# A change to a kernel

A Trainium2 kernel in Tile. Each change is traced through the code before it is run; then its result is given, and at the end why.

## The inputs

From the reference program:

~~~python
D_MODEL = 1024
BATCH = 1
SEQ = 512
DEPTH = 1
GRID_W = 64
CTX_LEN = 256
EPS = 1e-6
N_MOD = 6
HG_HEADS = 8
HG_DK = 128
HG_DV = 128
HG_WIDTH = HG_HEADS * HG_DK
HG_CHUNK = 32
CONV_WIDTH = D_MODEL
CONV_K = 3
N_HEADS = 16
N_KV_HEADS = 4
HEAD_DIM = 64
GQA_GROUP = N_HEADS // N_KV_HEADS
ATTN_WIDTH = N_HEADS * HEAD_DIM
KV_WIDTH = N_KV_HEADS * HEAD_DIM
Q_BLOCK = 128
ROPE_THETA = 10000.0
ATTN_SCALE = HEAD_DIM ** -0.5
N_BRANCHES = 3
IN_SPLITS = (HG_WIDTH,) * 5 + (CONV_WIDTH,) * 3 + (ATTN_WIDTH, KV_WIDTH, KV_WIDTH) + (D_MODEL,) * N_BRANCHES
IN_WIDTH = 5 * HG_WIDTH + 3 * CONV_WIDTH + ATTN_WIDTH + 2 * KV_WIDTH + N_BRANCHES * D_MODEL
N_EXPERTS = 16
EXPERT_FF = 1024
CAPACITY_FACTOR = 2
CHUNK = 64
MIX_WIDTH = D_MODEL
POOL_WIDTH = MIX_WIDTH // 2
POOL_WINDOWS = (2, 4, 8, 16)
POOL_GROUPS = len(POOL_WINDOWS)
POOL_GROUP_DIM = POOL_WIDTH // POOL_GROUPS
DN_WIDTH = MIX_WIDTH - POOL_WIDTH
DN_HEADS = 4
DN_HEAD_DIM = DN_WIDTH // DN_HEADS
CONV_K_2 = 4
def setup_inputs(seed=0):
    out = dict(first_inputs(seed))
    for name, value in second_inputs(seed + 1).items():
        if name != "x":
            out[name + "_2"] = value
    return out
def setup_inputs(seed=0):
    import zlib
    import numpy as np
    out = dict(_drawn_inputs(seed))
    spreads = {}
    factors = {'ctx': 6.029,
     'c_ctx': 2.868,
     'hg_norm_g': 4.095,
     'q_norm_g': 8.0,
     'k_norm_g': 8.0,
     'dt_bias_2': 64.0,
     'dn_out_norm_g_2': 4.206,
     'norm_xattn_g_2': 8.0,
     'mem_norm_g_2': 8.0,
     'a_log_2': 8.0,
     'norm_mlp_g_2': 6.505}
    for name, (base, spread) in spreads.items():
        noise = np.random.default_rng([zlib.crc32(name.encode()), seed]).standard_normal(out[name].shape)
        drawn = base * np.exp(spread * noise) if base else spread * noise
        out[name] = jnp.asarray(drawn.astype(out[name].dtype))
    for name, factor in factors.items():
        out[name] = (out[name] * factor).astype(out[name].dtype)
    return out
~~~

## The kernel

This version passes the check below. Parts that the changes do not touch are left out, as marked.

~~~python
import numpy as np
import concourse.bass as bass
import concourse.tile as tile
from concourse import mybir
FT = mybir.dt.float32
FR = mybir.dt.float32r
U8 = mybir.dt.uint8
AF = mybir.ActivationFunctionType
OP = mybir.AluOpType
AX = mybir.AxisListType
PSUM = bass.MemoryType.PSUM
D = 1024
KK = 8
S = 512
C = 256
T = S + C
EPS = 1e-6
PRIO = 200
FILLQ = (8,) * 8 + (0, 0)
NO = 1
LATE = 6
QD = 2
KEYS = 3
MODS = ((8, 11), (11, 14), (14, 17), (17, 24))
MU = 2
MG = 2
SOL = ((0, 8, 5, 1), (2, 9, 7, 3), (4, 6, 10, 11))
XB = 1
RB = 1
XQ = 1
VS = 0
HQ, HF, HB, HI, HG = 0, 1024, 2048, 3072, 4096
P5, P6, P7 = 5120, 6144, 7168
AQ, AK, AV = 8192, 9216, 9472
GATES = (9728, 10752, 11776)
# ... lines 36 to 62 left out
class Net:
    def __init__(self, tc, I, out, dbg=None):
        self.tc, self.nc, self.I, self.out, self.dbg = tc, tc.nc, I, out, dbg or {}
        self.ahead, self.loaded, self.neven, self.nodd = [], {}, 0, 0
    def dump(self, name, src):
        if name in self.dbg:
            self.nc.gpsimd.dma_start(self.dbg[name], src)
    def wload(self, src, c0, n=256, k0=0):
        w = self.wp.tile([128, KK, 256], FT, name="raw", tag="raw", bufs=3)
        self.nc.sync.dma_start(w[:, :, :n], src.rearrange("(kk p) n -> p kk n", p=128)[:, k0:k0 + KK, c0:c0 + n])
        if self.ahead:
            a = self.ahead.pop(0)
            self.loaded[a] = self.eload(*a)
        return w
    def wload2(self, src, c0, c1):
        w = self.wp.tile([128, KK, 256], FT, name="raw", tag="raw", bufs=3)
        v = src.rearrange("(kk p) n -> p kk n", p=128)
        self.nc.sync.dma_start(w[:, :, :128], v[:, :, c0:c0 + 128])
        self.nc.sync.dma_start(w[:, :, 128:], v[:, :, c1:c1 + 128])
        return w
    def wsplit(self, raw, n=256):
        nc = self.nc
        wh = self.wp.tile([128, KK, 256], FR, name="wh", tag="wh", bufs=2)
        wl = self.wp.tile([128, KK, 256], FR, name="wl", tag="wl", bufs=2)
        with self.tc.high_priority(offset=PRIO):
            for a in (0, 4):
                nc.scalar.copy(wh[:, a:a + 4, :n], raw[:, a:a + 4, :n])
                nc.vector.tensor_sub(wl[:, a:a + 4, :n], raw[:, a:a + 4, :n], wh[:, a:a + 4, :n].bitcast(FT))
        return wh, wl
    def lin_f(self, *args, **kw):
        for _ in self.lin_steps(*args, **kw):
            pass
    def lin_steps(self, ps, w, c0, x, t0, n, m=128):
        (wh, wl), (xh, xl) = w, x
        for k in range(KK):
            a, b = wh[:, k, c0:c0 + m], wl[:, k, c0:c0 + m]
            xa, xb = xh[k][:, t0:t0 + n], xl[k][:, t0:t0 + n]
            self.nc.tensor.matmul(ps, a, xa, start=k == 0, stop=False)
            self.nc.tensor.matmul(ps, a, xb, start=False, stop=False)
            self.nc.tensor.matmul(ps, b, xa, start=False, stop=k == KK - 1)
            yield
    def lin_f2(self, w, x, halves=False):
        ps = [self.lin() for a in range(2)]
        for t0 in (0, 256) if halves else (0,):
            n = 256 if halves else S
            for a in range(2):
                self.lin_f(ps[a][:, t0:t0 + n], w, 128 * a, x, t0, n)
        return ps
    def lin_n(self, ps, w, c0, x, t0, n, start=True, stop=True):
        (wh, wl), (xh, xl) = w, x
        for k in range(KK):
            a, b = wh[:, k, c0:c0 + n], wl[:, k, c0:c0 + n]
            xa, xb = xh[k][:, t0:t0 + 128], xl[k][:, t0:t0 + 128]
            self.nc.tensor.matmul(ps, xa, a, start=start and k == 0, stop=False)
            self.nc.tensor.matmul(ps, xa, b, start=False, stop=False)
            self.nc.tensor.matmul(ps, xb, a, start=False, stop=stop and k == KK - 1)
    def lin(self, name="lin"):
        return self.pp.tile([128, 512], FT, name=name, tag="lin", bufs=self.nlin)
    def rstd(self, ss, n, dst):
        nc = self.nc
        nc.scalar.activation(dst, ss, AF.Ln, bias=self.eps, scale=1.0 / n)
        nc.scalar.activation(dst, dst, AF.Exp, scale=-0.5)
    def log_sigmoid(self, dst, z, tmp):
        nc = self.nc
        nc.scalar.activation(tmp, z, AF.Abs)
        nc.scalar.activation(tmp, tmp, AF.Exp, scale=-1.0)
        nc.scalar.activation(tmp, tmp, AF.Ln, bias=self.one[:tmp.shape[0]])
        nc.vector.scalar_tensor_tensor(dst, z, 0.0, tmp, op0=OP.min, op1=OP.subtract)
    def constants(self):
        nc, tc, I = self.nc, self.tc, self.I
        with tc.high_priority():
            nc.scalar.preload_act_table_set("natural_log_exp_and_others")
        self.cp = tc.alloc_tile_pool(name="consts", bufs=1, side="left")
        cp = self.cp
        self.pa = cp.tile([128, 112], FT, name="pa")
        nc.gpsimd.dma_start(self.pa, I["cols_a"])
        self.kc = cp.tile([128, 466], FT, name="kc")
        nc.gpsimd.dma_start(self.kc, I["kc"])
        self.lvm = cp.tile([128, 7, 128], U8, name="lvm")
        self.ident = self.kc[:, :128]
        self.identr = cp.tile([128, 128], FR, name="identr")
        nc.vector.tensor_copy(self.identr, self.ident)
        self.ones = cp.tile([128, 128], FT, name="ones")
        nc.vector.memset(self.ones, 1.0)
        self.one = self.ones[:, 0:1]
        self.epst = cp.tile([128, 1], FT, name="epst")
        nc.vector.memset(self.epst, EPS)
        self.eps = self.epst[:, 0:1]
        self.mhalf = cp.tile([128, 1], FT, name="mhalf")
        nc.vector.memset(self.mhalf, -0.5)
        self.qkg = cp.tile([128, 2, 64], FT, name="qkg")
        nc.gpsimd.dma_start(self.qkg.rearrange("p a b -> p (a b)"),
                            bass.AP(tensor=I["qkg"].tensor, offset=I["qkg"].offset, ap=[[0, 128], [1, 128]]))
        self.pc = cp.tile([128, 101], FT, name="pc")
        self.lnd = cp.tile([128, 1], FT, name="lnd")
        nc.vector.memset(self.lnd, float(-0.5 * np.log(128.0)))
        self.rope = self.kc[:, 130:386].rearrange("p (a t i) -> p a t i", a=2, t=4)
        self.mod = cp.tile([128, 48, 2], FT, name="mod")
        self.ab = cp.tile([128, 8, 8], FT, name="ab")
        self.a2 = cp.tile([128, 8], FT, name="a2")
        self.lg0 = cp.tile([128, 16], FT, name="lg0")
        self.ssq = cp.tile([128, 4, 4], FT, name="ssq")
        self.wp = tc.alloc_tile_pool(name="weights", bufs=1, side="left")
    def mask_u8(self, dst, src):
        p = self.tc.alloc_tile_pool(name="maskp", bufs=1, side="left", reuse_waits="tile")
        t = p.tile(list(dst.shape), FT, name="maskf")
        self.nc.gpsimd.dma_start(t, src)
        self.nc.vector.tensor_copy(dst, t)
        p.release()
    def mod_start(self):
        nc, cp = self.nc, self.cp
        cc = self.pa[:, PC:PC + 16]
        t = cp.tile([128, 16], FT, name="ct")
        s = cp.tile([128, 16], FT, name="cs")
        self.log_sigmoid(s, cc, t)
        nc.scalar.activation(s, s, AF.Exp)
        self.cst = cp.tile([128, KK, 32], FT, name="cst")
        nc.vector.memset(self.cst, 0.0)
        nc.vector.tensor_mul(self.cst[:, :, 0], s[:, :8], cc[:, :8])
        nc.vector.tensor_mul(self.cst[:, :, 1], s[:, 8:], cc[:, 8:])
    def mod_cols(self, gs):
        nc = self.nc
        for g in gs:
# ... lines 186 to 190 left out
            part = self.ap.tile([128, 256], FT, name="mpart", tag="mpart", bufs=2)
            nc.scalar.copy(part, ps[:, :256])
            pt = self.pp.tile([128, 2, 128], FT, name="mcols", tag="tp", bufs=2)
# ... lines 194 to 197 left out
            nc.vector.tensor_add(self.mod[:, j], self.mod[:, j],
                                 self.pa[:, PAB + 2 * g:PAB + 2 * g + 2, None].to_broadcast([128, 2, 2]))
    def pow_rstd(self, dst, ss, n, sub=None):
        nc = self.nc
        nc.vector.tensor_scalar(dst, ss, 1.0 / n, EPS, op0=OP.mult, op1=OP.add)
        nc.gpsimd.tensor_tensor(dst, dst, self.mhalf[:, :1].to_broadcast(list(dst.shape)), op=OP.pow)
    def norm_in(self):
        nc, I = self.nc, self.I
        sp = self.ap
        xn = []
        src = [I["ctx"][0, 128 * t:128 * t + 128] for t in range(2)] + [I["x"][0, 128 * t:128 * t + 128] for t in range(4)]
        for t in range(6):
            x = sp.tile([128, D], FT, name=f"xn{t}")
            nc.sync.dma_start(x, src[t])
            xn.append(x)
        ss = sp.tile([128, 8], FT, name="ss")
        sq = sp.tile([128, D], FT, name="sqj")
        for t in range(6):
            nc.scalar.activation(sq, xn[t], AF.Square, accum_out=ss[:, t:t + 1])
            if t % 2:
                self.pow_rstd(ss[:, t - 1:t + 1], ss[:, t - 1:t + 1], D)
# ... lines 219 to 221 left out
    def norm_in2(self, xn, ks):
        nc, sp = self.nc, self.ap
        one = self.ab
        a, b = ks[0], ks[-1] + 1
        for q in range(2):
            nc.vector.scalar_tensor_tensor(one[:, 2 * q, a:b], self.mod[:, 8 + a:8 + b, q], 1.0, self.pa[:, PN1 + a:PN1 + b],
                                           op0=OP.add, op1=OP.mult)
            nc.vector.tensor_copy(one[:, 2 * q + 1, a:b], self.mod[:, a:b, q])
        for k in ks:
            pl = self.pp.tile([128, 512], FT, name="plat", tag="lvl", bufs=2)
# ... lines 232 to 235 left out
            for ps, n, q, (hh, hl) in ((pc[:, :C], C, 2, self.hc), (pl, S, 0, self.hx)):
                f = sp.tile([128, S], FT, name="hf", bufs=4)[:, :n]
                if q:
                    nc.scalar.activation(f, ps, AF.Identity, scale=one[:, q, k:k + 1], bias=one[:, q + 1, k:k + 1])
                else:
                    nc.vector.tensor_scalar(f, ps, one[:, q, k:k + 1], one[:, q + 1, k:k + 1], op0=OP.mult, op1=OP.add)
                nc.scalar.copy(hh[k], f)
                nc.vector.tensor_sub(hl[k], f, hh[k].bitcast(FT))
    def hgrn(self):
        nc, sp, W = self.nc, self.ap, self.I["w_in"][0]
        for hd in range(8):
            if hd % 2 == 0:
                v = sp.tile([128, 6, 256], FT, name="v", bufs=2)
# ... lines 249 to 256 left out
            if hd % 2:
                self.mod_cols(range(*MODS[hd // 2]))
        self.dump("aT", self.aT)
    def hgrn_head(self, hd, v):
        nc, sp, W = self.nc, self.ap, self.I["w_in"][0]
        q = sp.tile([128, S], FT, name="q", bufs=2)
        g = sp.tile([128, S], FT, name="g", bufs=2)
        Qf = sp.tile([128, 2 * T + 128], FT, name="Q", bufs=2)
        z = Qf[:, :2 * T]
        Q = z.rearrange("p (d t) -> p d t", d=2)
        Ff = sp.tile([128, 2 * T + 2], FT, name="F", bufs=1)
        F = Ff[:, :2 * T]
        Rf = sp.tile([128, 2 * S + 128], FT, name="R", bufs=2)
        R = Rf[:, :2 * S].rearrange("p (d t) -> p d t", d=2)
        wa = self.wsplit(self.wload2(W, HQ + 128 * hd, HF + 128 * hd))
        wb = self.wsplit(self.wload2(W, HB + 128 * hd, HG + 128 * hd))
        def zlin(d, w, c0):
            ps = self.lin()
            self.lin_f(ps[:, :C], w, c0, self.hc, 0, C)
            nc.scalar.copy(Q[:, d, :C], ps[:, :C])
            ps = self.lin()
            self.lin_f(ps, w, c0, self.hx, 0, S)
            nc.scalar.copy(Q[:, d, C:], ps)
        zlin(0, wa, 128)
        zlin(1, wb, 0)
        ps = self.lin()
        self.lin_f(ps, wa, 0, self.hx, 0, S)
        nc.scalar.copy(q, ps)
        ps = self.lin()
# ... lines 286 to 289 left out
        if hd == 0:
            km = sp.tile([128, 896], FT, name="km", tag="SA")
            nc.gpsimd.dma_start(km, self.I["km"])
            nc.vector.tensor_copy(self.lvm.rearrange("p a b -> p (a b)"), km)
        nc.scalar.activation(F, F, AF.Exp)
        nc.scalar.activation(z, z, AF.Exp)
        nc.vector.tensor_mul(R, F.rearrange("p (d t) -> p d t", d=2)[:, ::-1, C:], q[:, None, :].to_broadcast([128, 2, S]))
        AT = sp.tile([128, 4, 128], FT, name="AT", bufs=2)
        ks = sp.tile([128, S], FT, name="ks", tag="ln", bufs=1)
        nc.vector.tensor_add(ks, Q[:, 0, C:], Q[:, 1, C:])
        ps = self.pp.tile([128, 4, 128], FT, name="dps", tag="lvl", bufs=2)
        for c in range(4):
            nc.tensor.matmul(ps[:, c], ks[:, 128 * c:128 * c + 128], q[:, 128 * c:128 * c + 128], start=True, stop=True)
        nc.scalar.copy(AT, ps)
        tot, L = Ff, T
        def zigzag(x, n, m):
            v = x[:, :2 * (n + m)].rearrange("p (h y) -> p h y", h=2)[:, :, :n]
            return v.rearrange("p h (b x) -> p b h x", x=2 * m)[:, :, :, :m]
        for lv in range(7):
            m = 1 << lv
            nb = T // (2 * m)
            ps = self.pp.tile([128, 4, 128], FT, name="lps", tag="lvl", bufs=2)
            X, Y = zigzag(Qf, T, m), zigzag(Rf, S, m)
            n4 = 64 // m
            Xc = sp.tile([128, 4, 128], FT, name="Xc", bufs=2)
            nc.scalar.copy(Xc.rearrange("p c i -> p (c i)").rearrange("p (b h x) -> p b h x", h=2, x=m), X[:, C // (2 * m):])
            for c in range(4):
                nc.tensor.matmul(ps[:, c].rearrange("p (b h x) -> p b h x", h=2, x=m), Xc[:, c], Y[:, c * n4:(c + 1) * n4],
                                 start=True, stop=True)
            tx = tot[:, 1:1 + 2 * (L - 1)].rearrange("p (h y) -> p h y", h=2)[:, :, ::2].rearrange("p h b -> p b h")
            ty = tot[:, :2 * (L + 1)].rearrange("p (h y) -> p h y", h=2)[:, ::-1, C // m:L:2].rearrange("p h b -> p b h")
            nc.vector.tensor_mul(Y, Y, ty[:, :, :, None].to_broadcast([128, S // (2 * m), 2, m]))
            nc.vector.tensor_mul(X, X, tx[:, :, :, None].to_broadcast([128, nb, 2, m]))
            nc.vector.copy_predicated(AT, self.lvm[:, lv, None, :].to_broadcast([128, 4, 128]), ps)
            nt = sp.tile([128, 2 * nb + 2], FT, name=f"tot{lv}", bufs=1)
            tv = tot[:, :2 * L].rearrange("p (x two) -> p two x", two=2)
            nc.vector.tensor_mul(nt[:, :2 * nb], tv[:, 0], tv[:, 1])
            tot, L = nt, nb
        SA = sp.tile([128, 2, 5, 128], FT, name="SA", bufs=1)
        for d in range(2):
            order = [0, 1, 2, 3, 4] if d == 0 else [1, 0, 5, 4, 3]
            kT = sp.tile([128, 5, 128], FT, name="kT", bufs=2)
            for j0, j1 in ((0, 4), (4, 5)):
                ps = self.pp.tile([128, 4, 128], FT, name="ktp", tag="tp", bufs=2)
# ... lines 334 to 336 left out
            for j0, j1 in ((0, 4), (4, 5)):
                ps = self.pp.tile([128, 4, 128], FT, name="ups", tag="tp", bufs=2)
                for j in range(j0, j1):
                    nc.tensor.matmul(ps[:, j - j0], kT[:, j], v[:, order[j]], start=True, stop=True)
                for j in range(j0, j1):
                    if j == 0:
# ... lines 343 to 347 left out
        o = self.pp.tile([128, 4, 128], FT, name="ops", tag="o", bufs=1)
        for c in range(4):
            t = slice(128 * c, 128 * c + 128)
            nc.tensor.matmul(o[:, c], v[:, 2 + c], AT[:, c], start=True, stop=False)
            nc.tensor.matmul(o[:, c], SA[:, 0, 1 + c], R[:, 1, t], start=False, stop=False)
            nc.tensor.matmul(o[:, c], SA[:, 1, 4 - c], R[:, 0, t], start=False, stop=True)
        o2 = o.rearrange("p c i -> p (c i)")
        os = sp.tile([128, S], FT, name="os", bufs=1)
        sq = sp.tile([128, S], FT, name="sq", bufs=1)
        nc.scalar.copy(os, o2)
        nc.scalar.activation(sq, o2, AF.Square)
        ms = self.pp.tile([128, 512], FT, name="ms", tag="lvl", bufs=2)
        nc.tensor.matmul(ms, self.ones, sq, start=True, stop=True)
        ln = sp.tile([128, S], FT, name="ln", bufs=1)
        self.log_sigmoid(sq, g, ln)
        nc.scalar.activation(ln, ms, AF.Ln, bias=self.eps, scale=1.0 / 128)
        nc.vector.scalar_tensor_tensor(sq, ln, -0.5, sq, op0=OP.mult, op1=OP.add)
        nc.scalar.activation(sq, sq, AF.Exp)
        nc.vector.tensor_mul(sq, sq, g)
        nc.vector.scalar_tensor_tensor(self.aT[:, hd], os, self.pa[:, PHG + hd:PHG + hd + 1], sq, op0=OP.mult, op1=OP.mult)
    def split(self, h, l, src):
        self.nc.scalar.copy(h, src)
        self.nc.vector.tensor_sub(l, src, h.bitcast(FT))
    def branch_tiles(self):
        self.br = [[self.mp.tile([128, S], FR, name=f"br{p}{k}", tag=f"br{p}{k}") for k in range(KK)] for p in "hl"]
    def sigmoid(self, dst, z, tmp):
        self.log_sigmoid(dst, z, tmp)
        self.nc.scalar.activation(dst, dst, AF.Exp)
    def gates(self, gate):
        self.sig = []
        for g in range(4):
            if g % 2 == 0:
                sg = self.ew0.tile([128, 2, 1024], FT, name="sig", tag="ew0", bufs=2).rearrange("p a (b n) -> p (a b) n", b=2)
# ... lines 381 to 388 left out
    def merge(self, gate, wproj, first):
        nc = self.nc
        mp = self.tc.alloc_tile_pool(name="sgp", bufs=1, side="left", reuse_waits="tile")
        for g in range(4):
# ... lines 393 to 399 left out
            for a in range(2 - len(sg)):
                ps = self.lin()
                self.lin_f(ps, w, 128 * a, self.hx, 0, S)
                s = mp.tile([128, S], FT, name="sig", bufs=3)
                tmp = mp.tile([128, S], FT, name="sigt", bufs=2)
# ... lines 405 to 413 left out
            for a in range(2):
# ... lines 415 to 420 left out
                else:
                    nc.vector.tensor_mul(sg[a], ps, sg[a])
                    nc.gpsimd.tensor_add(y, y, sg[a])
        mp.release()
    def conv(self):
        nc, sp, W = self.nc, self.ap, self.I["w_in"][0]
        for g in range(4):
            w6 = self.wsplit(self.wload(W, P6 + 256 * g))
            p6 = []
            for a in range(2):
                ps = self.lin()
                self.lin_f(ps, w6, 128 * a, self.hx, 0, S)
                t = sp.tile([128, S], FT, name="p6", bufs=2)
# ... lines 434 to 437 left out
            for a in range(2):
# ... lines 439 to 442 left out
                u = sp.tile([128, S + 2], FT, name="u", bufs=2)
                nc.gpsimd.memset(u[:, 0:1], 0.0)
                nc.gpsimd.memset(u[:, S + 1:S + 2], 0.0)
                nc.vector.tensor_mul(u[:, 1:S + 1], ps, p6[a])
                y = sp.tile([128, S], FT, name="cy", bufs=2)
# ... lines 448 to 458 left out
    def rope_tables(self, w):
        nc = self.nc
        self.tab = self.qp.tile([128, 2, 4, 64], FT, name="tab")
        sc = 1.0 if w else 0.125
        ge = self.qkg[:, w].rearrange("p (i two) -> p two i", two=2)
        c, s = [self.tab[:, a].rearrange("p t (i two) -> p t two i", two=2) for a in range(2)]
        for e in range(2):
            g = ge[:, e, None, :].to_broadcast([128, 4, 32])
            nc.vector.scalar_tensor_tensor(c[:, :, e], self.rope[:, 0], sc, g, op0=OP.mult, op1=OP.mult)
            nc.vector.scalar_tensor_tensor(s[:, :, 1 - e], self.rope[:, 1], -sc if e else sc, g, op0=OP.mult, op1=OP.mult)
    def qk_stats(self, ps):
        nc, sp = self.nc, self.qp
        sq = sp.tile([128, 8, 64], FT, name="nsq", bufs=2)
        ss = sp.tile([128, 8], FT, name="nss", bufs=2)
        nc.scalar.activation(sq, ps.rearrange("p (h d) -> p h d", h=8), AF.Square)
        nc.vector.reduce_sum(ss, sq, axis=AX.X)
        self.pow_rstd(ss, ss, 64)
        return ss, sq
    def qk_norm(self, dst, ps, stats, which, t):
        nc = self.nc
        ss, sq = stats
        flat = dst.rearrange("p t (h d) -> p (t h) d", h=4)
        nc.vector.tensor_mul(flat, ps.rearrange("p (h d) -> p h d", h=8), ss[:, :, None].to_broadcast([128, 8, 64]))
        if t is None:
            nc.vector.tensor_mul(flat, flat, self.qkg[:, which, None, :].to_broadcast([128, 8, 64]))
            return
        tab = lambda a: self.tab[:, a, t:t + 2, None, :].to_broadcast([128, 2, 4, 64])
        four = lambda x: x.rearrange("p (t h) d -> p t h d", t=2)
        pair = lambda x: x.rearrange("p t h (i two) -> p t h i two", two=2)
        nc.vector.tensor_mul(pair(four(sq)), pair(four(flat))[:, :, :, :, ::-1], pair(tab(1)))
        nc.vector.tensor_mul(four(flat), four(flat), tab(0))
        nc.vector.tensor_add(flat, flat, sq)
    def attn_kv(self):
        nc, W = self.nc, self.I["w_in"][0]
        self.rope_tables(1)
        self.kn = self.kvp.tile([128, 6, 256], FT, name="kn")
        self.vn = self.kvp.tile([128, 6, 256], FT, name="vn")
# ... lines 496 to 505 left out
    def attn_keys(self, g):
        nc, sp = self.nc, self.ap
        kg = self.kn[:, :, None, 64 * g:64 * g + 64].to_broadcast([128, 6, 2, 64])
        kd = [sp.tile([128, 6, 2, 64], FR, name="kd", tag="P", bufs=4) for p in range(2)]
        nc.scalar.copy(kd[0], kg)
        nc.vector.tensor_sub(kd[1], kg, kd[0].bitcast(FT))
        kT = []
        for p in range(2):
            t_ = (self.ap2 if g % 2 else self.ap).tile([128, 768], FR, name=f"kT{p}")
            for a, b in ((0, 4), (4, 6)):
                ps = self.pp.tile([128, 4, 128], FR, name="ktp", tag="tp", bufs=self.ntp)
# ... lines 517 to 521 left out
    def attn_queries(self):
        nc, sp, W = self.nc, self.qp, self.I["w_in"][0]
        self.rope_tables(0)
        self.qT, st = [], {}
        for i in range(10):
            if i < 8:
                g, t2 = divmod(i, 2)
                if t2 == 0:
                    w = self.wsplit(self.wload(W, AQ + 256 * g))
                    self.qT.append([self.mp.tile([128, S], FR, name="qT", tag=f"br{p}{k}") for k in (2 * g, 2 * g + 1) for p in "hl"])
# ... lines 532 to 536 left out
            if 1 <= i < 9:
                ps, stats = st[i - 1]
                qn = sp.tile([128, 2, 256], FT, name="qn", bufs=2)
                self.qk_norm(qn, ps, stats, 0, 2 * ((i - 1) % 2))
                qd = st[i - 1] = sp.tile([128, 8, 2, 64], FR, name="qd", bufs=QD)
# ... lines 542 to 544 left out
            if i >= 2:
                g, t2 = divmod(i - 2, 2)
                for hp in range(2):
                    pt = self.pp.tile([128, 2, 2, 128], FR, name="qtp", tag="tp", bufs=2)
# ... lines 549 to 553 left out
    def attention(self):
        P, PT, sm = {}, {}, {}
        for i in range(36):
            if i < 32:
                if i % 4 == 0:
                    sm[i // 4] = self.ap.tile([128, 4, 2], FT, name="sm", bufs=2)
# ... lines 560 to 570 left out
            if p >= 0 and v == 2:
                self.attn_out(p)
            if i % 8 == KEYS and i < 24:
                self.kT.append(self.attn_keys(i // 8 + 1))
    def turned(self, n):
        pool, tag = (self.ap2, "PT") if n % 5 == 4 else (self.lp, f"hx{n % 5}")
        return pool.tile([128, 4, S], FT, name="PT", tag=tag)
    def advance(self, n):
        for _ in range(n):
            next(self.filler, None)
    def attn_scores(self, i, sm):
        nc, sp = self.nc, self.ap
        g, pair, t = i // 8, i // 4 % 2, i % 4
        kT, qT = self.kT[g], self.qT[g]
        P = []
        for hh in range(2):
            s = self.sps.tile([128, 768], FT, name="s", tag="s", bufs=2)
# ... lines 588 to 591 left out
            mx = sp.tile([128, 1], FT, name="mx", bufs=4)
            nc.vector.reduce_max(mx, s, axis=AX.X, negate=True)
            P.append(sp.tile([128, 768], FT, name="P", bufs=4))
            nc.scalar.activation(P[hh], s, AF.Exp, bias=mx, accum_out=sm[:, t, hh:hh + 1])
        return P
    def attn_turn(self, P, pt, t, a):
        nc = self.nc
        ps = self.pp.tile([128, 4, 128], FT, name="ptp", tag="tp", bufs=self.ntp)
        for i in range(4):
            kt = 2 * a + i // 2
            nc.tensor.transpose(ps[:, i], P[i % 2][:, 128 * kt:128 * kt + 128], self.ident)
        dst = pt[:, :, 128 * t:128 * t + 128]
        if a == 1:
            nc.vector.tensor_copy(dst, ps)
        else:
            nc.scalar.copy(dst, ps)
    def attn_values(self, p, PT, kts):
        g = p // 2
        if kts[0] == 0:
            self.oT = self.pp.tile([128, 512], FT, name="oT", tag="o", bufs=NO)
        for kt in kts:
            for hh in range(2):
                self.nc.tensor.matmul(self.oT[64 * hh:64 * hh + 64], self.vn[:, kt, 64 * g:64 * g + 64],
                                      PT[kt // 2][:, 2 * (kt % 2) + hh], start=kt == 0, stop=kt == 5)
    def attn_sums(self, k, sm):
        nc = self.nc
        nc.vector.reciprocal(sm, sm)
        self.br[0][k], self.br[1][k] = sh = [self.mp.tile([128, S], FR, name="ao", tag=f"br{p}{k}") for p in "hl"]
        s4 = [x.rearrange("p (t h d) -> p t h d", t=4, h=2) for x in sh]
        sb = sm[:, :, :, None].to_broadcast([128, 4, 2, 64])
        nc.gpsimd.tensor_copy(s4[0], sb)
        nc.gpsimd.tensor_sub(s4[1], sb, s4[0].bitcast(FT))
    def attn_out(self, k):
        nc = self.nc
        f = self.ap2.tile([128, S], FT, name="of", bufs=2)
        nc.scalar.copy(f, self.oT)
        sh = self.br[0][k], self.br[1][k]
        rb = self.pp.tile([128, 512], FT, name="rb", tag="tp", bufs=self.ntp)
        for t in range(4):
            for p in range(2):
                nc.tensor.matmul(rb[:, 128 * t:128 * t + 128], sh[p][:, 128 * t:128 * t + 128], self.identr,
                                 start=p == 0, stop=p == 1)
        nc.vector.tensor_mul(f, f, rb)
        self.split(sh[0], sh[1], f)
    def row(self, dst, cols, j0):
        nc = self.nc
        for a in range(2):
            ps = self.lin("rowp")
            for j in range(4):
                nc.tensor.matmul(ps[:, 128 * j:128 * j + 128], cols[:, j0 + 4 * a + j:j0 + 4 * a + j + 1].to_broadcast([128, 128]),
                                 self.ident, start=True, stop=True)
            nc.scalar.copy(dst[:, 512 * a:512 * a + 512], ps)
    def out_proj(self):
        nc, sp, I = self.nc, self.ap, self.I
# ... lines 646 to 649 left out
        x1 = self.x1 = self.xp.tile([128, 4, D], FT, name="x1", tag="x")
        ga = sp.tile([128, D], FT, name="ga")
        self.row(ga, self.mod[:, :, 0], 16)
        nc.gpsimd.dma_start(x1, I["x"][0].rearrange("(t p) d -> p t d", p=128))
        rw = sp.tile([128, KK, 16], FT, name="rw")
        nc.gpsimd.dma_start(rw, I["router_w"][0].rearrange("(kk p) e -> p kk e", p=128))
        nc.vector.scalar_tensor_tensor(self.a2, self.mod[:, 32:40, 0], 1.0, self.pa[:, PN2:PN2 + 8], op0=OP.add, op1=OP.mult)
        ps = self.pp.tile([128, 16], FT, name="lg0", tag="y", bufs=2)
# ... lines 658 to 660 left out
        lg = self.lg = self.pp.tile([128, 4, 16], FT, name="lg", tag="y", bufs=2)
        for g in range(4):
            w = self.wsplit(self.wload(I["w_out"][0], 256 * g))
            cs = slice(256 * g, 256 * g + 256)
            for t in range(4):
                ps = self.lin()
                self.lin_n(ps[:, :256], w, 0, (yh, yl), 128 * t, 256)
                y = sp.tile([128, 256], FT, name="yo", bufs=2)
# ... lines 669 to 671 left out
            for k in (2 * g, 2 * g + 1):
                ps = self.pp.tile([128, 4, 128], FT, name="x1t", tag="tp", bufs=2)
                for t in range(4):
                    nc.tensor.transpose(ps[:, t], x1[:, t, 128 * k:128 * k + 128], self.ident)
                hT = sp.tile([128, 4, 128], FT, name="x1T", bufs=2)
# ... lines 677 to 679 left out
    def route(self):
        nc, I, sp, rp = self.nc, self.I, self.mop, self.ap
        x1, lg = self.x1, self.lg
        r = rp.tile([128, 4], FT, name="r")
        nc.vector.reduce_sum(r, self.ssq, axis=AX.X)
        self.pow_rstd(r, r, D)
        aff = self.aff = sp.tile([128, 4, 16], FT, name="aff")
        mx = rp.tile([128, 4], FT, name="mx")
# ... lines 688 to 695 left out
        wk = [rp.tile([16, S], FT, name=f"wk{i}") for i in range(2)]
        ps = self.pp.tile([128, 512], FT, name="afp", tag="tp", bufs=2)
# ... lines 698 to 700 left out
        m8 = rp.tile([16, 8], FT, name="m8")
# ... lines 702 to 709 left out
        ps = self.pp.tile([128, 4, 16], FT, name="slp", tag="y", bufs=2)
        for t in range(4):
            nc.tensor.transpose(ps[:, t], msk[:, 128 * t:128 * t + 128], self.ident[:16, :16])
        self.slot = sp.tile([128, 4, 16], FT, name="slot")
        nc.vector.tensor_copy(self.slot, ps)
        self.h2 = sp.tile([128, 4, D], FT, name="h2")
        for t in range(4):
            nc.scalar.activation(self.h2[:, t], x1[:, t], AF.Copy, scale=r[:, t:t + 1])
        self.gfrow = sp.tile([128, D], FT, name="gfrow")
        self.row(self.gfrow, self.mod[:, :, 0], 40)
    def eload(self, src, e, k0):
        if (src, e, k0) in self.loaded:
            return self.loaded.pop((src, e, k0))
        if e % 2:
            t, b = (("raw", 3), ("wh", 2), ("wl", 2))[(0, 0, 0, 1, 1, 2, 2)[self.nodd % 7]]
            w = self.wp.tile([128, KK, 256], FT, name="ew", tag=t, bufs=b).rearrange("p (a b) n -> p a (b n)", b=4)
            self.nodd += 1
        else:
            p, b = (("ewp", 4), ("ew0", 2), ("ewq", 2))[(0, 0, 0, 0, 1, 1, 2, 2)[self.neven % 8]]
            w = getattr(self, p).tile([128, 2, 1024], FT, name="ew", tag=p, bufs=b)
# ... lines 730 to 732 left out
    def pair_mm(self, src, p, lhs):
        ps = [self.lin("pair") for j in range(2)]
        for k0 in range(0, KK, 2):
            w = [self.eload(src, 2 * p + e, k0) for e in range(2)]
            for k in range(2):
                for j in range(2):
                    for e in range(2):
                        self.nc.tensor.matmul(ps[j][64 * e:64 * e + 64], lhs[:, k0 + k, 64 * e:64 * e + 64],
                                              w[e][:, k, 512 * j:512 * j + 512], start=k0 + k == 0, stop=k0 + k == 7)
        return ps
    def expert_pair(self, p):
        nc, I, sp = self.nc, self.I, self.ep
        G = self.xtp.tile([128, 4, 2, 64], FT, name="G", bufs=2)
# ... lines 746 to 748 left out
        XT = self.xtp.tile([128, KK, 128], FT, name="XT", bufs=XB)
        for a in range(2):
            ps = self.pp.tile([128, 4, 128], FT, name="xtp", tag="tp", bufs=2)
# ... lines 752 to 759 left out
        hT = sp.tile([128, KK, 128], FT, name="hT", bufs=1)
        g2 = self.pair_mm("w_gate", p, XT)
        sg2 = []
        for j in range(2):
            sg = sp.tile([128, 512], FT, name="sg", bufs=3)
# ... lines 765 to 767 left out
        ps = self.pp.tile([128, 512], FT, name="gtp", tag="tp", bufs=2)
        for t in range(4):
            nc.tensor.transpose(ps[:, 128 * t:128 * t + 128], Gf[:, t], self.ident)
        GT = self.sp.tile([128, S], FT, name="GT", bufs=2)
        nc.scalar.copy(GT, ps)
        ps = self.pp.tile([128, 2], FT, name="wsp", tag="tp", bufs=2)
        for t in range(4):
            nc.tensor.matmul(ps, Gf[:, t], self.aff[:, t, 2 * p:2 * p + 2], start=t == 0, stop=t == 3)
        ws = sp.tile([128, 1], FT, name="ws", bufs=2)
# ... lines 777 to 779 left out
        for j in range(2):
            nc.vector.tensor_mul(sg2[j], sg2[j], u2[j])
            ps = self.pp.tile([128, 4, 128], FT, name="htp", tag="tp", bufs=2)
# ... lines 783 to 787 left out
        for j in range(2):
            ys = self.sp.tile([128, 512], FT, name="ys", bufs=2)
# ... lines 790 to 792 left out
    def scatter(self, t, GT, ys2):
        for j in range(2):
            o = self.pp.tile([128, 512], FT, name="sps", tag="y", bufs=2)
            self.nc.tensor.matmul(o, GT[:, 128 * t:128 * t + 128], ys2[j], start=True, stop=True)
            m = self.x1[:, t, 512 * j:512 * j + 512]
            self.nc.vector.tensor_add(m, m, o)
    def norm_pair(self, x, pr, r, gain, dst, tmp, tag="b", bufs=3):
        nc = self.nc
        xn = tmp.tile([128, 2, D], FT, name="nx", bufs=2)
        for i in range(2):
            nc.vector.tensor_scalar(xn[:, i], x[i], r[:, i:i + 1], None, op0=OP.mult)
        for b in range(4):
            ps = self.pp.tile([128, 2, 256], FT, name="ntp", tag=tag, bufs=bufs)
# ... lines 806 to 814 left out
    def chunk_norm(self, t, g, tmp, gain, dst):
        nc = self.nc
        q = tmp.tile([128, 256], FT, name="nq", bufs=2)
        nc.scalar.activation(q, self.x1[:, t, 256 * g:256 * g + 256], AF.Square, accum_out=self.ssq[:, t, g:g + 1])
        if g == 3 and t % 2:
            p = t // 2
            r = tmp.tile([128, 2], FT, name="nr", bufs=2)
            nc.vector.reduce_sum(r, self.ssq[:, t - 1:t + 1], axis=AX.X)
            self.pow_rstd(r, r, D)
            self.norm_pair([self.x1[:, t - 1], self.x1[:, t]], p, r, gain, dst, tmp)
    def hl(self, pool, name, n):
        return [[pool.tile([128, n], FR, name=f"{name}{p}{k}") for k in range(KK)] for p in "hl"]
    def mem_norm(self):
        nc, lp = self.nc, self.lp
        r = self.cp.tile([128, 2], FT, name="memr")
        m = lp.tile([128, 2, D], FT, name="mem", tag="hx2")
        self.mst = lp.tile([128, 4, 512], FT, name="mst", tag="hx3")
        ss = self.cp.tile([128, 2], FT, name="memss")
# ... lines 833 to 838 left out
        h, l = [lp.tile([128, KK, 256], FR, name=f"mT{p}", tag=f"hx{p}") for p in range(2)]
        for b in range(4):
            ps = self.pp.tile([128, 2, 256], FT, name="mtp", tag="tp", bufs=2)
# ... lines 842 to 852 left out
        nc, I, mT = self.nc, self.I, self.mT
# ... lines 854 to 868 left out
    def entry2(self, last):
        nc, sp, x = self.nc, self.ap, self.x1
        fin = []
        for pr in range(2):
            xf = sp.tile([128, 2, D], FT, name="xf", bufs=2)
            ss = sp.tile([128, 2, 2], FT, name="ss", bufs=2)
            for i in range(2):
# ... lines 876 to 878 left out
                sq = sp.tile([128, D], FT, name="sqj")
# ... lines 880 to 890 left out
    def bcast_row(self, dst, i):
        r = self.I["rows"]
        self.nc.gpsimd.dma_start(dst, bass.AP(tensor=r.tensor, offset=r.offset + i * D, ap=[[0, 128], [1, D]]))
    def delta_load(self):
        nc, I, sp = self.nc, self.I, self.bgp
        self.f2 = sp.tile([128, 3, 128], FT, name="f2")
        nc.gpsimd.dma_start(self.f2.rearrange("p a b -> p (a b)"), I["kc2"])
        self.m2 = sp.tile([128, 7, 128], U8, name="m2")
        self.mask_u8(self.m2.rearrange("p a b -> p (a b)"), I["km2"])
        self.baw = sp.tile([128, KK, 8], FT, name="baw")
        nc.gpsimd.dma_start(self.baw, I["w_in_2"][0].rearrange("(kk p) n -> p kk n", p=128)[:, :, 2560:2568])
        self.al = sp.tile([36, 2], FT, name="al")
        nc.gpsimd.dma_start(self.al[32:36], I["ad"])
    def delta_prep(self):
        nc, I, sp = self.nc, self.I, self.bgp
        tp, raw, al = self.dt, self.baw, self.al
        wf = self.wp.tile([128, KK, 256], FT, name="raw", tag="raw", bufs=3)
# ... lines 908 to 910 left out
        ps = self.lin()
        self.lin_f(ps[:36], self.wsplit(wf, 36), 0, self.hn, 0, S, m=36)
        bg = sp.tile([64, S], FT, name="bg")
        t1, t2, t3 = [tp.tile([36, S], FT, name="bt", tag=t) for t in ("pw0", "pw1", "eg")]
        nc.vector.memset(bg, 0.0)
        self.sigmoid(bg[0:4], ps[0:4], t1[0:4])
        A = slice(32, 36)
# ... lines 918 to 927 left out
        mk = tp.tile([36, S], U8, name="bmk")
# ... lines 929 to 937 left out
        self.bgs = sp.tile([128, S], FR, name="bgs")
        self.split(self.bgs[:64], self.bgs[64:], bg)
        self.sel = sp.tile([128, 8], FR, name="sel")
        for a in range(2):
            nc.vector.tensor_add(self.sel[:, 4 * a:4 * a + 4], self.ident[:, 32 * a:32 * a + 4], self.ident[:, 64 + 32 * a:68 + 32 * a])
        ps = self.pp.tile([128, 4, 36], FT, name="bgc", tag="tp", bufs=2)
        for c in range(4):
            nc.tensor.transpose(ps[:, c], bg[:36, 128 * c:128 * c + 128], self.ident[:36, :36])
        self.bgc = sp.tile([128, 4, 36], FT, name="bgc")
        nc.vector.tensor_copy(self.bgc, ps)
    def silu_conv(self, dst, ps, blk):
        nc, sp = self.nc, self.dt
        w = [self.pc[:, QCV + 12 * i + blk:QCV + 12 * i + blk + 1] for i in range(4)]
        y = sp.tile([128, S], FT, name="cvy", bufs=2)
        nc.scalar.activation(y, ps, AF.Copy, scale=w[3])
        for i in (2, 1, 0):
            sh = 3 - i
            nc.vector.scalar_tensor_tensor(y[:, sh:], ps[:, :S - sh], w[i], y[:, sh:], op0=OP.mult, op1=OP.add)
        t = sp.tile([128, S], FT, name="cvt", bufs=2)
        self.sigmoid(dst, y, t)
        nc.vector.tensor_mul(dst, dst, y)
    def delta_in(self, hd):
        nc, sp, W = self.nc, self.dt, self.I["w_in_2"][0]
        X = self.hn
        t4 = lambda name, pool=sp, **kw: pool.tile([128, 4, 128], FT, name=name, **kw)
        qT, kT, vT = [sp.tile([128, S], FT, name=n, bufs=2) for n in ("dq", "dk", "dv")]
        w = self.wsplit(self.wload2(W, 512 + 128 * hd, 1024 + 128 * hd))
        for a, (dst, blk) in enumerate(((qT, hd), (kT, 4 + hd))):
# ... lines 966 to 968 left out
            sq = sp.tile([128, S], FT, name="cvt", bufs=2)
            nc.scalar.activation(sq, dst, AF.Square)
            ss = self.pp.tile([128, 512], FT, name="dss", tag="b", bufs=3)
# ... lines 972 to 976 left out
        ps = self.lin()
        self.lin_f(ps, w, 0, X, 0, S)
        self.silu_conv(vT, ps, 8 + hd)
        ps = self.lin()
        self.lin_f(ps, w, 128, X, 0, S)
        z = self.dp.tile([128, S], FT, name=f"dz{hd}")
        zs = sp.tile([128, S], FT, name="cvy", bufs=2)
# ... lines 984 to 986 left out
        gr = self.pp.tile([128, 4, 128], FT, name="gr", tag="b", bufs=3)
# ... lines 988 to 994 left out
        col = self.dp.tile([128, 4, 3], FT, name=f"col{hd}")
# ... lines 996 to 1001 left out
        br = self.pp.tile([128, 4, 128], FT, name="brow", tag="b", bufs=3)
        nc.tensor.matmul(br.rearrange("p c i -> p (c i)"), self.sel[:, hd:hd + 1].to_broadcast([128, 128]), self.bgs, start=True, stop=True)
        LT = t4(f"LT{hd}", self.dp)
        ps = self.pp.tile([128, 4, 128], FT, name="kk", tag="b", bufs=3)
# ... lines 1006 to 1009 left out
        at = t4(f"at{hd}", self.dp)
        ps = self.pp.tile([128, 4, 128], FT, name="qk", tag="b", bufs=3)
# ... lines 1012 to 1018 left out
        ps = self.pp.tile([128, 4, 128], FT, name="ktk", tag="tp", bufs=2)
# ... lines 1020 to 1023 left out
        ps = self.pp.tile([128, 4, 128], FT, name="vtk", tag="tp", bufs=2)
# ... lines 1025 to 1028 left out
    def delta_solve(self):
        nc, sp = self.nc, self.dt
        ps4 = lambda name, tag, bufs: self.pp.tile([128, 4, 128], FT, name=name, tag=tag, bufs=bufs)
        heads = range(4)
        tags = [(t, 2) for t in ("dq", "dk", "dv", "cvy", "cvt")] + [("dm", 1), ("eg", 1)]
        mats = [sp.tile([128, 4, 128], FT, name="sol", tag=t, bufs=b) for t, b in tags for _ in range(b)]
        Dm, Tm, Ym = [[mats[j] for j in js] for js in SOL]
        vst = [sp.tile([128, 4, 128], FT, name="vst", tag=f"pw{i}") for i in range(2)]
# ... lines 1037 to 1040 left out
        for lv in range(1, 7):
            for h in heads:
                LT = self.dh[h][2]
# ... lines 1044 to 1064 left out
        self.pp = self.tc.alloc_tile_pool(name="psum_h", bufs=1, side="right", reuse_waits="tile", space=PSUM)
        St = [None] * 4
        o = [ps4(f"ops{h}", f"o{h}", 1) for h in heads]
        for c in range(4):
            for h in heads:
                z, col, LT, at, qe, kt, vb = self.dh[h]
                ps = self.pp.tile([128, 128], FT, name="vnp", tag="y2", bufs=2)
# ... lines 1072 to 1077 left out
                if c < 3:
                    vs = vst[c % 2][:, h]
                    nc.scalar.activation(vs, ps, AF.Copy, scale=col[:, c, 0:1])
                    pu = self.pp.tile([128, 128], FT, name="stp", tag="z2", bufs=2)
# ... lines 1082 to 1090 left out
        for h in heads:
# ... lines 1092 to 1094 left out
            ms = self.pp.tile([128, 512], FT, name="dms", tag=("y2", "z2")[h % 2], bufs=2)
# ... lines 1096 to 1100 left out
    def pool_group(self, gi, halves=False):
        nc, sp, I = self.nc, self.dt, self.I
        if gi == 0:
            self.wpool = sp.tile([128, 4, 128], FT, name="wpool")
            nc.gpsimd.dma_start(self.wpool, I["w_pool_2"][0].rearrange("g c d -> c g d"))
            self.ypool = self.yp.tile([128, 4, S], FT, name="ypool")
        w = self.wsplit(self.wload(I["w_in_2"][0], 128 * gi, 128), 128)
        ps = self.lin()
# ... lines 1109 to 1111 left out
        u = sp.tile([128, S], FT, name="pu", tag="cvy", bufs=2)
        nc.scalar.copy(u, ps)
        cur = u
        for i in range(gi + 1):
            sh = 1 << i
            nx = sp.tile([128, S], FT, name="pw", tag=f"pw{i % 2}")
# ... lines 1118 to 1121 left out
        pl = sp.tile([128, S], FT, name="pl", tag="cvt", bufs=2)
        nc.vector.scalar_tensor_tensor(pl, cur, 1.0 / wd, u, op0=OP.mult, op1=OP.subtract)
        t = sp.tile([128, 16], FT, name="pe", bufs=2)
        nc.vector.tensor_mul(t[:, :wd - 1], cur[:, :wd - 1], self.kc[:, 450:450 + wd - 1])
        nc.vector.tensor_sub(pl[:, :wd - 1], t[:, :wd - 1], u[:, :wd - 1])
        ps = self.pp.tile([128, 512], FT, name="pmx", tag="b", bufs=3)
        nc.tensor.matmul(ps, self.wpool[:, gi], pl, start=True, stop=True)
        nc.scalar.activation(self.ypool[:, gi], ps, AF.Copy, scale=self.pc[:, QPS + gi:QPS + gi + 1])
    def add_lin(self, src, x, gain, dst, tmp):
        for g in range(4):
            w = self.wsplit(self.wload(src[0], 256 * g))
            for t in range(4):
                ps = self.lin()
                self.lin_n(ps[:, :256], w, 0, x, 128 * t, 256)
                d = self.x1[:, t, 256 * g:256 * g + 256]
                self.nc.vector.tensor_add(d, d, ps[:, :256])
                self.chunk_norm(t, g, tmp, gain, dst)
    def mem_head(self, g):
        nc, sp = self.nc, self.ap
        raw = sp.tile([128, 4, 256], FT, name="mraw", bufs=RB)
        nc.gpsimd.dma_start(raw[:, :2].rearrange("p j n -> p (j n)"), self.mkd[:, 512 * g:512 * g + 512])
        nc.gpsimd.dma_start(raw[:, 2:], self.mvd.rearrange("p (j n) -> p j n", j=2)[:, :, 256 * g:256 * g + 256])
        h, l = [sp.tile([128, 4, 256], FR, name=f"mkv{p}", bufs=2) for p in "hl"]
        self.split(h, l, raw)
        return h, l
    def cross(self):
        nc, sp, I = self.nc, self.ap, self.I
        passes = ((0, 0), (0, 1), (1, 0))
        kv = self.mem_head(0)
        for g in range(4):
            w = self.wsplit(self.wload(I["w_xq_2"][0], 256 * g))
            q = [sp.tile([128, 2, S], FR, name=f"xq{p}", bufs=XQ) for p in "hl"]
# ... lines 1154 to 1158 left out
            P = sp.tile([128, 4, 256], FT, name="xP", bufs=2)
            for t in range(4):
                s = self.pp.tile([128, 256], FT, name="xs", tag="b", bufs=3)
# ... lines 1162 to 1165 left out
                st = sp.tile([128, 4], FT, name="xst", bufs=3)
# ... lines 1167 to 1171 left out
            PT = [sp.tile([128, 2, S], FR, name=f"xPT{p}", bufs=XQ) for p in "hl"]
            for j in range(2):
                ps = self.pp.tile([128, 4, 128], FT, name="xpt", tag="tp", bufs=2)
# ... lines 1175 to 1177 left out
            for a in range(2):
                k = 2 * g + a
                o = self.pp.tile([128, 512], FT, name="xo", tag="b", bufs=3)
# ... lines 1181 to 1185 left out
    def mlp(self):
        nc, sp, I = self.nc, self.ap, self.I
        self.fgrow = sp.tile([128, D], FT, name="fgrow")
        self.bcast_row(self.fgrow, 1)
        for half in range(2):
            ah, al = [], []
            for g in range(8):
                w = self.wsplit(self.wload(I["w_up_2"][0], 2048 * half + 256 * g))
                for ps in self.lin_f2(w, self.hn, half == 0 and g == 0):
                    r = sp.tile([128, S], FT, name="mr", bufs=2)
                    nc.scalar.activation(r, ps, AF.Relu)
                    nc.vector.tensor_mul(r, r, r)
                    h_ = sp.tile([128, S], FR, name="mh", bufs=18)
                    l_ = sp.tile([128, S], FR, name="ml", bufs=18)
# ... lines 1200 to 1202 left out
            for g in range(4):
                w = [self.wsplit(self.wload(I["w_down_2"][0], 256 * g, k0=16 * half + 8 * j)) for j in range(2)]
                for t in range(4):
# ... lines 1206 to 1211 left out
                    if half:
                        q = sp.tile([128, 256], FT, name="nq", bufs=2)
# ... lines 1214 to 1216 left out
    def final(self, t):
        nc, sp, x = self.nc, self.ap, self.x1
        r = sp.tile([128, 1], FT, name="fr", bufs=2)
        nc.vector.reduce_sum(r, self.ssq[:, t:t + 1], axis=AX.X)
        self.pow_rstd(r, r, D)
        nc.vector.scalar_tensor_tensor(x[:, t], x[:, t], r, self.fgrow, op0=OP.mult, op1=OP.mult)
        nc.sync.dma_start(self.out[0, 128 * t:128 * t + 128], x[:, t])
    def build(self):
        tc = self.tc
        P = lambda name, side="right", **kw: tc.alloc_tile_pool(name=name, bufs=1, side=side, reuse_waits="tile", **kw)
# ... lines 1227 to 1229 left out
        self.aT = self.xp.tile([128, KK, S], FT, name="aT", tag="x")
        self.hcp = P("hctx", "left")
        self.hc = [[self.hcp.tile([128, C], FR, name=f"hc{p}{k}") for k in range(KK)] for p in "hl"]
        self.lp = P("long")
        hx = [self.lp.tile([128, 4, S], FR, name="hx", tag=f"hx{i}") for i in range(4)]
# ... lines 1235 to 1252 left out
        self.yT = self.xp.tile([128, KK, S], FT, name="yT", tag="x")
# ... lines 1254 to 1270 left out
        self.fill = lambda: self.sps.tile([128, 768], FT, name="fill", tag="s", bufs=2)[:, :512]
# ... lines 1272 to 1285 left out
        self.lin = lambda name="lin": self.pp.tile([128, 512], FT, name=name, tag="gu", bufs=4)
# ... lines 1287 to 1290 left out
        self.mkd, self.mvd = [self.nc.dram_tensor(n, (128, 2 * D), FT, kind="Internal").ap() for n in ("mk_dram", "mv_dram")]
# ... lines 1292 to 1308 left out
        self.sp = P("scatter")
        self.fgrow = self.sp.tile([128, D], FT, name="fgrow0")
# ... lines 1311 to 1339 left out
        for hd in range(4):
# ... lines 1341 to 1356 left out
        hl2 = lambda: [[self.hnp.tile([128, S], FR, name=f"hx{p}{k}", tag=f"hx{p}{k}") for k in range(KK)] for p in "hl"]
# ... lines 1358 to 1378 left out
_INS = ["x", "ctx", "ada_w", "w_in", "w_proj_a", "w_proj_b", "w_proj_c", "w_out", "router_w", "w_gate", "w_up", "w_down",
        "mem_2", "w_in_2", "w_pool_2", "w_out_2", "w_xq_2", "w_xk_2", "w_xv_2", "w_xo_2", "w_up_2", "w_down_2",
        "cols_a", "cols_c", "rows", "qkg", "ad", "kc", "km", "kc2", "km2"]
_OUTS = [((1, 512, 1024), "float32")]
def host_arrays(inputs):
    d = {k: np.ascontiguousarray(inputs[k]) for k in _INS if k in inputs}
    def cols(names):
        return np.ascontiguousarray(np.concatenate([np.asarray(inputs[k]).reshape(-1, 128).T for k in names], axis=1))
    d["cols_a"] = cols(("c", "c_ctx", "ada_b", "norm1_g", "norm2_g", "hg_norm_g", "conv_w"))
    d["cols_c"] = cols(("norm_mix_g_2", "pool_scale_2", "conv_w_2", "norm_xattn_g_2", "mem_norm_g_2", "norm_mlp_g_2",
                        "final_norm_g", "final_norm_g_2", "dn_out_norm_g_2"))
    d["rows"] = np.concatenate([np.asarray(inputs[k]).reshape(1, -1) for k in ("final_norm_g", "final_norm_g_2")], axis=0)
    d["qkg"] = np.concatenate([np.asarray(inputs["q_norm_g"]), np.asarray(inputs["k_norm_g"])], axis=1)
    d["ad"] = np.ascontiguousarray(np.concatenate([np.asarray(inputs["a_log_2"]), np.asarray(inputs["dt_bias_2"])], axis=0).T)
    d["kc"], d["km"], d["kc2"], d["km2"] = shape_constants()
    return d
def kernel(**inputs):
    import concourse.bacc as bacc
    from concourse.bass_utils import run_bass_kernel_spmd
    nc = bacc.Bacc("TRN2", target_bir_lowering=False, num_devices=1)
    arrays = host_arrays(inputs)
    I = {k: nc.dram_tensor(f"in_{k}", v.shape, mybir.dt.from_np(v.dtype), kind="ExternalInput").ap() for k, v in arrays.items()}
    out = nc.dram_tensor("out", (1, S, D), FT, kind="ExternalOutput").ap()
    with tile.TileContext(nc) as tc:
        Net(tc, I, out).build()
    r = run_bass_kernel_spmd(nc, [{f"in_{k}": v for k, v in arrays.items()}], core_ids=[0])
    return r.results[0]["out"]
~~~

## The check

Each version is built for the chip and then run in the instruction-level simulator with its race detector on. The run must end, and the outputs must be finite and agree with the reference within bounds. A version can fail by a data race, a semaphore race, a deadlock, NaN or inf, wrong values, a read of memory that it has not written, or a refusal by the build. The simulator fills memory that was never written with NaN and refuses most reads of bytes that still belong to an earlier tile. Tile gives a tile its slot at its first write; tiles of one tag take their slots in the order in which the code first writes them, while other ready work may be reordered; a deadlock over slots is found when the kernel is built.

## Change 1, to the kernel above

~~~diff
--- before.py
+++ after.py
@@ -20,7 +20,7 @@
 NO = 1
 LATE = 6
 QD = 2
-KEYS = 3
+KEYS = 5
 MODS = ((8, 11), (11, 14), (14, 17), (17, 24))
 MU = 2
 MG = 2
@@ -29,6 +29,7 @@
 RB = 1
 XQ = 1
 VS = 0
+HE = lambda nc: nc.gpsimd
 HQ, HF, HB, HI, HG = 0, 1024, 2048, 3072, 4096
 P5, P6, P7 = 5120, 6144, 7168
 AQ, AK, AV = 8192, 9216, 9472
@@ -142,9 +143,11 @@
         self.ident = self.kc[:, :128]
         self.identr = cp.tile([128, 128], FR, name="identr")
         nc.vector.tensor_copy(self.identr, self.ident)
-        self.ones = cp.tile([128, 128], FT, name="ones")
-        nc.vector.memset(self.ones, 1.0)
-        self.one = self.ones[:, 0:1]
+        one, oner = [cp.tile([128, 1], ty, name=n) for n, ty in (("one", FT), ("oner", FR))]
+        nc.vector.memset(one, 1.0)
+        nc.vector.tensor_copy(oner, one)
+        self.one = one[:, 0:1]
+        self.ones, self.onesr = [x.to_broadcast([128, 128]) for x in (one, oner)]
         self.epst = cp.tile([128, 1], FT, name="epst")
         nc.vector.memset(self.epst, EPS)
         self.eps = self.epst[:, 0:1]
@@ -353,12 +356,10 @@
             nc.tensor.matmul(o[:, c], SA[:, 1, 4 - c], R[:, 0, t], start=False, stop=True)
         o2 = o.rearrange("p c i -> p (c i)")
         os = sp.tile([128, S], FT, name="os", bufs=1)
-        sq = sp.tile([128, S], FT, name="sq", bufs=1)
         nc.scalar.copy(os, o2)
-        nc.scalar.activation(sq, o2, AF.Square)
         ms = self.pp.tile([128, 512], FT, name="ms", tag="lvl", bufs=2)
-        nc.tensor.matmul(ms, self.ones, sq, start=True, stop=True)
-        ln = sp.tile([128, S], FT, name="ln", bufs=1)
+        self.square_sums(ms, o2, self.aT[:, hd], *[sp.tile([128, S], FR, name=n, bufs=1) for n in ("ln", "sq")], HE(nc))
+        sq, ln = [sp.tile([128, S], FT, name=n, bufs=1) for n in ("sq", "ln")]
         self.log_sigmoid(sq, g, ln)
         nc.scalar.activation(ln, ms, AF.Ln, bias=self.eps, scale=1.0 / 128)
         nc.vector.scalar_tensor_tensor(sq, ln, -0.5, sq, op0=OP.mult, op1=OP.add)
@@ -368,6 +369,13 @@
     def split(self, h, l, src):
         self.nc.scalar.copy(h, src)
         self.nc.vector.tensor_sub(l, src, h.bitcast(FT))
+    def square_sums(self, ps, x, sq, h, l, eng):
+        nc = self.nc
+        nc.scalar.activation(sq, x, AF.Square)
+        nc.scalar.activation(h, x, AF.Square)
+        eng.tensor_sub(l, sq, h.bitcast(FT))
+        for i, p in enumerate((h, l)):
+            nc.tensor.matmul(ps, self.onesr, p, start=i == 0, stop=i == 1)
     def branch_tiles(self):
         self.br = [[self.mp.tile([128, S], FR, name=f"br{p}{k}", tag=f"br{p}{k}") for k in range(KK)] for p in "hl"]
     def sigmoid(self, dst, z, tmp):
~~~

### Trace

1. The diff, in order.
 - `KEYS` goes from 3 to 5. It moves the `attn_keys` call in `attention`, with tag `P` (4 slots), tag `tp` and the `kT` tiles.
 - `HE` is a new module-level lambda returning `nc.gpsimd`.
 - In `constants`, the `[128, 128]` tile `ones` becomes two `[128, 1]` tiles, `one` (FT) and `oner` (FR). `self.ones` and `self.onesr` become broadcast views.
 - In `hgrn_head`, the fp32 square and matmul become `square_sums`. It uses `self.aT[:, hd]` as fp32 scratch and FR tiles in tags `ln` and `sq`. FT tiles of the same two tags follow.
 - `square_sums` is a new method: two ACT squares, one GpSimd subtraction and two matmuls into `ms` (tag `lvl`).

2. `KEYS`: the trips. The condition is `if i % 8 == KEYS and i < 24`, with argument `i // 8 + 1`. The calls were at i = 3, 11, 19 and are now at i = 5, 13, 21, still with g = 1, 2, 3. `attn_scores` reads `self.kT[g]` with `g = i // 8`, so index 1 is first needed at i = 8, index 2 at 16 and index 3 at 24. Each append precedes its first use by three trips, and no index runs out.

3. `KEYS`: the kT slots. The tile comes from `self.ap2 if g % 2 else self.ap`, with names `kT0` and `kT1`. At i = 13, g = 2 takes the slots of g = 0, whose last scores were written at i = 7. At i = 21, g = 3 takes those of g = 1, last used at i = 15. In each case the old readers come earlier in the code than the new first write, so the slot wait points backward.

4. `KEYS`: could tag `P` now close a cycle? Each trip below 32 makes two `P` tiles, and `attn_keys` makes two `kd` tiles in the same four slots. Both `kd` tiles are consumed inside `attn_keys`, where they are turned into `kT`. The call stands at the end of the trip, after the trip's other calls. Lines 560 to 570, which place the turns, are left out. A steady pipeline has the same set of live `P` tiles at the end of trip 5 as of trip 3, unless a hidden line branches on i in between. The visible phase-dependent work is the `sm` tile made at `i % 4 == 0` and `attn_out` at v == 2, which uses `self.oT`, `of`, `rb` and the `br` tiles; neither uses `P`. `rb` and the `ktp` tiles share `tp`, but each is read within its own call. No forward slot wait shows.

5. `one` and `oner`. `memset(one, 1.0)` on VectorE writes the FT column, then `tensor_copy(oner, one)` converts it to FR. `self.one = one[:, 0:1]` keeps the shape used by `bias=self.one[:tmp.shape[0]]`. Both columns are fully written on 128 partitions before any later use, and Tile orders the copy after the memset. The names are new in `consts`; the local `one` in `norm_in2` is just `self.ab`. Space shrinks.

6. Is a step-0 stationary operand legal? `row` passes `cols[:, ...].to_broadcast([128, 128])` as an fp32 stationary operand. `delta_in` passes `self.sel[:, hd:hd + 1].to_broadcast([128, 128])`, an FR one, against the FR `self.bgs`. Both forms are therefore in the kernel that the build accepts. The broadcast steps along the free dimension while dim 0 still steps one row per partition, as the Trainium skill's SBUF page demands. Other users of `self.ones` lie in lines left out; as a matmul operand the view has the same shape and values.

7. `square_sums`, operands. `x` is `o2`, PSUM fp32 `[128, 512]`, one bank. ScalarE reads it twice, into `aT[:, hd]` (FT) and `h` (FR). The subtraction runs on GpSimd; does it touch PSUM, which the Trainium skill's PSUM page forbids? Its inputs are `sq` = `aT[:, hd]` and `h.bitcast(FT)`, its output `l`, all in SBUF. `attn_sums` already has `nc.gpsimd.tensor_sub(s4[1], sb, s4[0].bitcast(FT))` with an FR output, the same form. All three operands span 128 partitions from 0, so each core reads its own partitions.

8. `square_sums`, values. `h` is the square rounded to FR and `l` the remainder, rounded again. The column sum is ones·h + ones·l, with ones exact in FR. This is the same split used by every `lin_steps` product. The matmuls have `start` True then False and `stop` False then True on one `[128, 512]` fp32 bank, so the second adds onto the first. Every output row carries the full sum, as with the old ones matrix.

9. Tags `ln` and `sq`. The comprehension binds `h` to tag `ln` and `l` to tag `sq`. First writes to `ln`, in code order: `ks` (read by the `dps` matmuls, well before), then `h`, then the FT `ln`, written by the Abs in `log_sigmoid`. The readers of `h` are the subtraction and the first matmul, both earlier than that Abs. First writes to `sq`: `l`, then the FT `sq`, written by `scalar_tensor_tensor` at the end of `log_sigmoid`. The only reader of `l` is the second matmul, also earlier. That matmul waits on `l` and on `ms`, neither of which needs the FT tiles. In the next head, `l` waits for the last read of the FT `sq`, which is the preceding head's final VectorE instruction. FR and FT are both 4 bytes, 2048 bytes per partition, so slot sizes match. The tile handles are rebound before `log_sigmoid(sq, g, ln)`, so no stale handle is read.

10. Scratch in `aT[:, hd]`: could the squares survive, or be overwritten too soon? The square is written by ScalarE, read by GpSimd and then replaced by the closing `scalar_tensor_tensor(self.aT[:, hd], os, ...)`. That instruction covers all 512 columns and does not read `aT`. Tile tracks the write after read on that tile across engines. The slice belongs to head hd alone, and the visible `aT` read, `dump`, follows the whole loop. Earlier heads' slices are untouched.

11. The bank `o` and neighbours. Readers of `o` are one copy and two Squares, all on ScalarE, after the twelve matmuls; the next head's `o` waits for them. `ms` is read by the Ln activation after the second matmul, through Tile's dependency. The removed `ones` matmul and the removed Square leave no manual wait behind, since all semaphores here are Tile's.

12. Weighing. No fault is met on the printed lines. The riskiest new access is the GpSimd read of `aT[:, hd]` before the same bytes receive the head's result. It closes with the tracked dependency from `eng.tensor_sub(l, sq, h.bitcast(FT))` to the final `scalar_tensor_tensor`. Some doubt remains over the hidden attention lines around the moved keys and over hidden uses of `self.ones`. The forecast is that the version builds, ends and agrees with the reference.

Verdict before the run: it passes the check (chance of passing: 88 in 100).

### Result

The version passed the check.

## Why change 1 passed

A near version deadlocked:

~~~text
DeadlockException: Deadlock detected!
Tile one_67 (needed by I-69, InstTensorCopy from kernel.py::148) is waiting for a slot of tag 'one' (without tag= or offset=, a tile's tag is its name) of pool 'consts' (bufs=1); all of that tag's slots are held by one_66.
Tile ln_970 (needed by I-971, InstActivation from kernel.py::128) is waiting for a slot of tag 'ln' (without tag= or offset=, a tile's tag is its name) of pool 'hgp' (bufs=1); all of that tag's slots are held by ln_962.
[cut]
~~~

From that version to this one:

~~~diff
--- before.py
+++ after.py
@@ -144,5 +144,5 @@
         self.identr = cp.tile([128, 128], FR, name="identr")
         nc.vector.tensor_copy(self.identr, self.ident)
-        one, oner = [cp.tile([128, 1], ty, name="one") for ty in (FT, FR)]
+        one, oner = [cp.tile([128, 1], ty, name=n) for n, ty in (("one", FT), ("oner", FR))]
         nc.vector.memset(one, 1.0)
         nc.vector.tensor_copy(oner, one)
~~~

The place that could most easily have broken is the pair of constant columns in `constants`. Pool `consts` is allocated with `bufs=1`, and a tile without `tag=` or `offset=` takes its name as its tag, as the message states. Both columns are needed together: `nc.vector.tensor_copy(oner, one)` reads `one` while it makes the first write to `oner`, and `self.one` stays in use as the bias in `log_sigmoid` through the heads.

The line that keeps it right is `for n, ty in (("one", FT), ("oner", FR))` with `name=n`: two names, two tags, two slots. In the near version both tiles carried `name="one"`, so `one_67` needed the single slot that `one_66` held. The copy that would fill `one_67` reads `one_66`, and later bias reads keep `one_66` alive, so the slot could not come free before the copy. The message names that copy, `I-69`, as the waiter.

The second entry, `ln_970` waiting on `ln_962`, is likely a consequence: the first `square_sums` matmul reads `self.onesr`, a view of the unwritten column, so the `h` tile in tag `ln` likely never finishes its last read. In this version that matmul can run, and `ln` and `sq` are each read out before the FT tiles are written.

On a chip. No chip run of this version is shown, and a pass in the simulator leaves that open.

The trace in hindsight. The forecast was right. Step 5 decided it by noting that "The names are new in `consts`", but it did not say that the name is the tag and `bufs=1` gives one slot, so distinct names are what separates the columns; its reason is incomplete there. Step 9 traced the `ln` and `sq` slots soundly, and step 7 the GpSimd operands. Step 12 called the `aT[:, hd]` scratch the riskiest access, while the near run broke at the constants. Step 4 rested on left-out lines of `attention` and on a guess of a steady pipeline; the pass settles that doubt for the build and simulator, and the doubt over hidden uses of `self.ones`.

To carry over. When a change makes several tiles in one comprehension from a `bufs=1` pool without `tag=` or `offset=`, check that each gets its own name, or that the tiles pass a large enough `bufs=` of their own, if they must be live together, since the name is the tag.
